# A change to a kernel

A Trainium2 kernel in Tile. Each change is traced through the code before it is run; then its result is given, and at the end why.

## The inputs

From the reference program:

~~~python
D_MODEL = 1024
BATCH = 1
SEQ = 1024
DEPTH = 1
NSA_HEADS = 8
NSA_KV_GROUPS = 2
NSA_HEAD_DIM = 64
CMP_BLOCK = 32
CMP_STRIDE = 16
CMP_HIDDEN = 128
SEL_BLOCK = 64
SEL_TOPK = 8
WINDOW = 512
Q_BLOCK = 128
GLA_HEADS = 4
GLA_DK = 64
GLA_DV = 128
GLA_CHUNK = 64
GLA_LOWRANK = 16
GLA_TAU = 16.0
D_FF = 2816
EPS = 1e-6
NEG_INF = -1e30
FORCE = 1e9
NSA_Q_W = NSA_HEADS * NSA_HEAD_DIM
NSA_KV_W = NSA_KV_GROUPS * NSA_HEAD_DIM
GLA_K_W = GLA_HEADS * GLA_DK
GLA_V_W = GLA_HEADS * GLA_DV
D_MIX = NSA_Q_W + GLA_V_W
IN_SPLITS = (NSA_Q_W, NSA_KV_W, NSA_KV_W, NSA_KV_W, NSA_KV_W, NSA_KV_W, NSA_KV_W, NSA_HEADS * 3, GLA_K_W, GLA_K_W, GLA_V_W, GLA_V_W, GLA_LOWRANK)
D_IN_PROJ = sum(IN_SPLITS)
kernel_name = 'nsa_gla_macaron_hybrid'
_drawn_inputs = setup_inputs
def setup_inputs(seed: int = 0) -> dict:
    key = jax.random.key(seed)
    ks = jax.random.split(key, 24)
    f32 = jnp.float32
    def nrm(k, shape, scale):
        return jax.random.normal(k, shape, f32) * scale
    def gain(k, n):
        return 1.0 + 0.02 * jax.random.normal(k, (DEPTH, n), f32)
    L = DEPTH
    return {
        'x': nrm(ks[0], (BATCH, SEQ, D_MODEL), 1.0),
        'ffn1_norm': gain(ks[1], D_MODEL),
        'ffn1_w_gate': nrm(ks[2], (L, D_MODEL, D_FF), D_MODEL ** -0.5),
        'ffn1_w_up': nrm(ks[3], (L, D_MODEL, D_FF), D_MODEL ** -0.5),
        'ffn1_w_down': nrm(ks[4], (L, D_FF, D_MODEL), D_FF ** -0.5),
        'mix_norm': gain(ks[5], D_MODEL),
        'w_in': nrm(ks[6], (L, D_MODEL, D_IN_PROJ), D_MODEL ** -0.5),
        'nsa_pe_k': nrm(ks[7], (L, CMP_BLOCK, NSA_HEAD_DIM), 0.02),
        'nsa_w1_k': nrm(ks[8], (L, CMP_BLOCK * NSA_HEAD_DIM, CMP_HIDDEN), (CMP_BLOCK * NSA_HEAD_DIM) ** -0.5),
        'nsa_w2_k': nrm(ks[9], (L, CMP_HIDDEN, NSA_HEAD_DIM), CMP_HIDDEN ** -0.5),
        'nsa_pe_v': nrm(ks[10], (L, CMP_BLOCK, NSA_HEAD_DIM), 0.02),
        'nsa_w1_v': nrm(ks[11], (L, CMP_BLOCK * NSA_HEAD_DIM, CMP_HIDDEN), (CMP_BLOCK * NSA_HEAD_DIM) ** -0.5),
        'nsa_w2_v': nrm(ks[12], (L, CMP_HIDDEN, NSA_HEAD_DIM), CMP_HIDDEN ** -0.5),
        'gla_w_a2': nrm(ks[13], (L, GLA_LOWRANK, GLA_K_W), GLA_LOWRANK ** -0.5),
        'gla_b_a': nrm(ks[14], (L, GLA_K_W), 0.1),
        'gla_norm': gain(ks[15], GLA_DV),
        'w_out': nrm(ks[16], (L, D_MIX, D_MODEL), D_MIX ** -0.5),
        'ffn2_norm': gain(ks[17], D_MODEL),
        'ffn2_w_gate': nrm(ks[18], (L, D_MODEL, D_FF), D_MODEL ** -0.5),
        'ffn2_w_up': nrm(ks[19], (L, D_MODEL, D_FF), D_MODEL ** -0.5),
        'ffn2_w_down': nrm(ks[20], (L, D_FF, D_MODEL), D_FF ** -0.5),
        'final_norm': 1.0 + 0.02 * jax.random.normal(ks[21], (D_MODEL,), f32),
    }
def setup_inputs(seed=0):
    import zlib
    import numpy as np
    out = dict(_drawn_inputs(seed))
    spreads = {}
    factors = {'ffn1_norm': 5.148,
     'mix_norm': 3.223,
     'nsa_pe_k': 200.0,
     'nsa_pe_v': 200.0,
     'gla_b_a': 3.404,
     'gla_norm': 21.069,
     'ffn2_norm': 29.276,
     'final_norm': 20.714}
    for name, (base, spread) in spreads.items():
        noise = np.random.default_rng([zlib.crc32(name.encode()), seed]).standard_normal(out[name].shape)
        drawn = base * np.exp(spread * noise) if base else spread * noise
        out[name] = __import__('jax').numpy.asarray(drawn.astype(out[name].dtype))
    for name, factor in factors.items():
        out[name] = (out[name] * factor).astype(out[name].dtype)
    return out
~~~

## The kernel

This version passes the check below. Parts that the changes do not touch are left out, as marked.

~~~python
from contextlib import ExitStack
import concourse.bass as bass
import concourse.tile as tile
from concourse import mybir
F32 = mybir.dt.float32
R32 = mybir.dt.float32r
BF = mybir.dt.bfloat16
I32 = mybir.dt.int32
AF = mybir.ActivationFunctionType
OP = mybir.AluOpType
AX = mybir.AxisListType
PSUM = bass.MemoryType.PSUM
D = 1024
T = 1024
KT = 8
FT = 22
EPS = 1e-6
NEG = -1e30
class Layer:
    def __init__(self, ctx, tc, ins, out, dbg):
        self.ctx, self.tc, self.nc = ctx, tc, tc.nc
        self.ins, self.out, self.dbg = ins, out, dbg
        nc = self.nc
        pool = lambda name, bufs=1, **kw: ctx.enter_context(tc.tile_pool(name=name, bufs=bufs, **kw))
        self.const = pool("const")
        self.ident = self.const.tile([128, 128], F32, name="ident")
        self.ones = self.const.tile([128, 1], F32, name="ones")
        self.gains = self.const.tile([128, 4, KT], F32, name="gains")
        self.mhalf = self.const.tile([128, 4], F32, name="mhalf")
# ... lines 30 to 32 left out
        self.ps = pool("ps", 1, space=PSUM)
# ... lines 34 to 36 left out
        self.side, self.owed, self.turn = [], 0, False
        ctx.enter_context(tc.manual_schedule())
    def tick(self, n=1):
        for _ in range(n):
            self.settle()
            if self.owed and (self.turn or not self.side):
                self.owed -= 1
                self.fetch()
                self.turn = False
            elif self.side:
                self.turn = True
                try:
                    next(self.side[0])
                except StopIteration:
                    self.side.pop(0)
    def drain(self):
        while self.side:
            self.tick()
    def later(self, n):
        self.owed += n
    def weight(self, i):
        while self.wnext <= i:
            self.owed -= 1
            self.fetch()
        if any(w is self.wtile[i] for w, _ in self.wrest):
            self.settle()
        return self.wtile[i]
    def load_consts(self):
        nc = self.nc
        nc.vector.memset(self.ones, 1.0)
        nc.vector.memset(self.mhalf, -0.5)
        nc.gpsimd.dma_start(self.ident, self.ins["c_ident"])
        nc.gpsimd.dma_start(self.gains, self.ins["gains"])
        self.cg = self.const.tile([128, 256], F32, name="cg")
        nc.gpsimd.dma_start(self.cg, self.ins["c_gla"])
        self.gn = self.const.tile([128, 128], F32, name="gn")
        nc.gpsimd.dma_start(self.gn, self.ins["gla_norm"].to_broadcast([128, 128]))
    def open_inner(self, h=[]):
        self.inner = self.inner or ExitStack()
        pool = lambda name, bufs: self.inner.enter_context(self.tc.tile_pool(name=name, bufs=bufs))
        self.ring = [pool(f"w{i}", 2) for i in range(3)]
        hp = pool("hp", 1)
        return h + [hp.tile([128, 2, KT, 512], R32, name=f"h{i}") for i in range(len(h), 2)]
    def open_half(self):
        self.inner = ExitStack()
        hp = self.inner.enter_context(self.tc.tile_pool(name="h0p", bufs=1))
        return [hp.tile([128, 2, KT, 512], R32, name="h0")]
    def close_inner(self):
        self.inner.close()
        self.inner = None
    def pair(self):
        return self.ps.tile([128, 2, 512], F32, name="pair", tag="s", bufs=2)
    def one_bank(self, i):
        return self.ps.tile([128, 512], F32, name="bank", tag=f"b{i}")
    def bank(self):
        self.nbank += 1
        return self.one_bank(self.nbank % 3)
    def split(self, hi, lo, src):
        self.nc.scalar.activation(hi, src, AF.Copy)
        self.nc.vector.tensor_tensor(lo, src, hi.bitcast(F32), OP.subtract)
    def mm3(self, ps, w, x, first, last):
        mm = self.nc.tensor.matmul
        mm(ps, w[0], x[0], start=first, stop=False, skip_group_check=True)
        mm(ps, w[0], x[1], start=False, stop=False, skip_group_check=True)
        mm(ps, w[1], x[0], start=False, stop=last, skip_group_check=True)
    def weights(self, srcs):
        self.wsrc, self.wraw, self.wtile, self.wrest, self.wnext = list(srcs), {}, {}, [], 0
    def raws(self, i):
        for j in range(i, min(i + 3, len(self.wsrc))):
            if j not in self.wraw:
                self.wraw[j] = self.raw.tile([128, 1024], F32, name="raw", tag="raw")
                self.nc.sync.dma_start(self.wraw[j], self.wsrc[j])
    def fetch(self, n=1):
        for _ in range(n):
            i = self.wnext
            if i >= len(self.wsrc):
                return
            self.raws(i)
            w = self.ring[i % 6 // 2].tile([128, 2, 1024], R32, name="w", tag="w")
            self.settle()
            self.nc.scalar.activation(w[:, 0], self.wraw[i], AF.Copy)
            self.wrest.append((w, self.wraw[i]))
            self.wtile[i] = w
            self.wnext += 1
    def settle(self):
        for w, raw in self.wrest:
            self.nc.vector.tensor_tensor(w[:, 1], raw, w[:, 0].bitcast(F32), OP.subtract)
        self.wrest = []
    def squares(self, st, x, half, k, eng):
        nc = self.nc
        ts = slice(half * 512, half * 512 + 512)
        n = st["n"] = st.get("n", 0) + 1
        sq = self.nt.tile([128, 512], F32, name="acc", bufs=1) if n == 1 else self.nt.tile([128, 512], F32, name="sq")
        nc.scalar.activation(sq, x[:, k, ts], AF.Square)
        st.setdefault("sums", []).append(sq)
        if n > 2:
            acc, prev, _ = st["sums"]
            eng.tensor_tensor(acc, acc, prev, OP.add)
            del st["sums"][1]
    def rms(self, st):
# ... lines 137 to 143 left out
        v = self.small.tile([128, 4], F32, name="v")
        nc.vector.tensor_scalar(v, ss, 1.0 / D, EPS, op0=OP.mult, op1=OP.add)
        r = self.small.tile([128, 4], F32, name="r")
# ... lines 147 to 154 left out
    def norm(self, st, x, h, which, half):
# ... lines 156 to 161 left out
        for k in range(KT + 1):
            if rest:
                rest[0].tensor_tensor(*rest[1:], OP.subtract)
            if k < KT:
                hf = self.nt.tile([128, 512], F32, name="hf")
# ... lines 167 to 171 left out
    def ffn(self, x, h, w, post):
        nc, tc = self.nc, self.tc
        with ExitStack() as ctx:
            tmp = ctx.enter_context(tc.tile_pool(name="tmp", bufs=2))
            ap = ctx.enter_context(tc.tile_pool(name="ap", bufs=2))
            NC = FT // 2
            def gidx(c, j):
                return w + (4 * c if c < 2 else 6 * c - 2) + 2 * j
            def didx(c, j):
                return w + (6 * c + 8 if c < NC - 1 else 6 * NC - 2) + j
            def act(c, j, half, a):
                p = self.pair()
                t = tmp.tile([128, 512], F32, name="t")
# ... lines 185 to 195 left out
                self.split(a[:, 0], a[:, 1], t)
            def down(c, a, half, last=False, last_chunk=False):
                ts = slice(half * 512, half * 512 + 512)
                for ot in range(KT):
# ... lines 200 to 214 left out
            for c in range(NC):
                a = {(j, half): ap.tile([128, 2, 512], R32, name=f"a{j}{half}")
# ... lines 217 to 237 left out
    def fm(self, i, cols, h, half):
        p, w = self.bank(), self.weight(i)
        for k in range(KT):
            ks = slice(k * 128, k * 128 + cols)
            self.mm3(p[:cols], (w[:, 0, ks], w[:, 1, ks]), (h[half][:, 0, k], h[half][:, 1, k]),
                     k == 0, k == KT - 1)
            if k % 2:
                self.tick()
        return p
    def tm(self, p, ws, n, h, i, ks=range(KT), first=True, last=True):
# ... lines 248 to 250 left out
        for k in ks:
# ... lines 252 to 258 left out
            if k % 2:
                self.tick()
    def gates_and_decays(self, gsT, gates, la, wa):
        nc = self.nc
        pg = self.pair()[:, 0].rearrange("p (i c) -> p i c", i=8)
# ... lines 264 to 266 left out
        nc.vector.tensor_scalar(gates, gates, 0.5, 0.5, op0=OP.mult, op1=OP.add)
# ... lines 268 to 280 left out
        nc.scalar.activation(la, la, AF.Exp, scale=-1.0)
        yield
        nc.scalar.activation(la, la, AF.Ln, bias=1.0)
# ... lines 284 to 288 left out
    def gla(self, h, qk, la, gv, wr, og_dram, one, work):
        nc, tc, ins = self.nc, self.tc, self.ins
        triu, amask, gn = self.cg[:, :128], self.cg[:, 128:].bitcast(I32), self.gn
        S = [one.tile([128, 2, 256], F32, name=f"S{i}") for i in range(2)]
        A_sb = [one.tile([128, 4, 128], F32, name=f"A{i}") for i in range(2)]
        qz = [one.tile([128, 2, 2, 128], F32, name=f"qz{i}") for i in range(2)]
        for t in S[:1] + A_sb + qz:
            nc.vector.memset(t, 0.0)
        def decay(i):
            ts = slice(i * 128, i * 128 + 128)
            st = D[i] = {"p": self.pair()}
            b = st["p"][:, 0, :256].rearrange("p (a t) -> p a t", a=2)
            for pr in range(2):
                nc.tensor.matmul(b[:, pr], la[:, i, pr * 128:pr * 128 + 128], triu,
                                 start=(pr == 0), stop=(pr == 1), skip_group_check=True)
            return b
        def decay2(i, b):
            ts = slice(i * 128, i * 128 + 128)
            eb = work.tile([128, 2, 128], F32, name="eb", bufs=3)
            nc.scalar.activation(eb, b, AF.Exp)
            ki = work.tile([128, 2, 128], F32, name="ki")
            nc.scalar.activation(ki, b, AF.Exp, scale=-1.0)
            bl = work.tile([128, 4, 1], F32, name="bl")
            b4 = b.rearrange("p a (c t) -> p (a c) t", c=2)
            nc.vector.tensor_copy(bl, b4[:, :, 63:64])
            es = work.tile([128, 4, 64], F32, name="es")
# ... lines 315 to 320 left out
        def decay3(i):
            ts = slice(i * 128, i * 128 + 128)
            for j in range(2):
                s = slice(j * 64, j * 64 + 64)
                nc.gpsimd.tensor_tensor(qz[i % 2][s, :, j], qk[s, 0:2, ts], D[i]["eb"][s], OP.mult)
        def scores(i, p):
            A = p[:, 1].rearrange("p (h t) -> p h t", h=4)
            for pr in range(2):
                nc.tensor.matmul(A[:, 2 * pr:2 * pr + 2], D[i]["ki"][:, pr], qz[i % 2][:, pr],
                                 start=True, stop=True)
            kp = p[:, 0, 256:].rearrange("p (a t) -> p a t", a=2)
            for pr in range(2):
                nc.tensor.transpose(kp[:, pr], D[i]["kst"][:, pr], self.ident)
            return A, kp
        def scores2(i, A, kp):
            am = A_sb[i % 2]
            nc.vector.copy_predicated(am, amask[:, None, :].to_broadcast([128, 4, 128]), A)
            kt = work.tile([128, 2, 128], F32, name="kt")
            nc.scalar.activation(kt, kp, AF.Copy)
            D[i].update(am=am, kt=kt)
        def update(kt, v):
            kv = self.pair().rearrange("p c (a v) -> p c a v", a=2)
            for c in range(2):
                cs = slice(c * 64, c * 64 + 64)
                for pr in range(2):
                    nc.tensor.matmul(kv[:, c, pr], kt[cs, pr], v[cs, pr * 256:pr * 256 + 256],
                                     start=True, stop=True)
            return kv
        def inter(i, c, o, eb, kv):
            cs = slice(c * 64, c * 64 + 64)
            if i or c:
                for hd in range(4):
                    nc.tensor.matmul(o[cs, hd], qz[i % 2][:, hd // 2, hd % 2, cs],
                                     S[c][:, hd // 2, hd % 2 * 128:hd % 2 * 128 + 128],
                                     start=False, stop=(c == 1 and hd == 3), skip_group_check=True)
            if i < 7 or c == 0:
                for pr in range(2):
                    nc.vector.scalar_tensor_tensor(S[1 - c][:, pr], S[c][:, pr],
                                                   eb[:, pr, c * 64 + 63:c * 64 + 64], kv[:, c, pr],
                                                   op0=OP.mult, op1=OP.add)
        def finish(i, o, sg):
            og = self.nt.tile([128, 512], F32, name="acc", bufs=1).rearrange("p (h t) -> p h t", h=4)
            nc.scalar.activation(og, o, AF.Square)
            ss = work.tile([128, 4], F32, name="ss")
            nc.vector.tensor_reduce(ss, og, AX.X, OP.add)
            nc.vector.tensor_scalar(ss, ss, 4.0 / 128, 4.0 * EPS, op0=OP.mult, op1=OP.add)
            nc.gpsimd.tensor_tensor(ss, ss, self.mhalf, OP.pow)
            og = self.nt.tile([128, 512], F32, name="sq").rearrange("p (h t) -> p h t", h=4)
            for hd in range(4):
                nc.vector.scalar_tensor_tensor(og[:, hd], o[:, hd], ss[:, hd:hd + 1], sg[:, hd],
                                               op0=OP.mult, op1=OP.mult)
            return og
        def out(i, og):
            pT = self.one_bank(3)
            for hd in range(4):
                nc.tensor.transpose(pT[:, hd * 128:hd * 128 + 128], og[:, hd], self.ident)
            ot = work.tile([128, 2, 512], R32, name="ot", bufs=1)
            self.split(ot[:, 0], ot[:, 1], pT)
            half, ts = i // 4, slice(i % 4 * 128, i % 4 * 128 + 128)
            for s in range(2):
                nc.sync.dma_start(og_dram[half][:, s, 4:8, ts],
                                  ot[:, s].bitcast(F32).rearrange("p (h t) -> p h t", h=4))
        def lead():
            for i in range(2):
                b = decay(i)
                decay2(i, b)
                yield
                decay3(i)
                yield
                yield
            p = self.pair()
            sc = scores(0, p)
            scores2(0, *sc)
            yield
# ... lines 395 to 397 left out
        for i in range(8):
# ... lines 399 to 420 left out
            sg = work.tile([128, 4, 128], F32, name="sg", bufs=1)
# ... lines 422 to 434 left out
    def compress(self, X, K1c, K2c, Vc, one):
        nc, tc, ins = self.nc, self.tc, self.ins
        kx = one.tile([128, 64], F32, name="kx")
# ... lines 438 to 442 left out
        W = []
        for b in range(2):
            W.append([one.tile([128, 16, 128], F32, name="w1"), one.tile([128, 64], F32, name="w2"),
                      one.tile([128, 16], F32, name="pe")])
# ... lines 447 to 449 left out
        for b, (w1, w2, pe) in enumerate(W):
# ... lines 451 to 460 left out
            pb = one.tile([128, 1], F32, name="pb")
            nc.vector.tensor_copy(pb, p[:, 128:129])
            z = one.tile([128, 126], F32, name="z")
            nc.vector.tensor_scalar(z, p[:, :126], pb, None, op0=OP.add)
            u = one.tile([128, 126], F32, name="u")
# ... lines 466 to 471 left out
            c = one.tile([64, 128], F32, name="c")
# ... lines 473 to 481 left out
            else:
# ... lines 483 to 486 left out
                for g in range(2):
                    s = slice(g * 64, g * 64 + 63)
                    cg = c[:63, g * 64:g * 64 + 64]
                    hi = one.tile([64, 64], R32, name="hi")
# ... lines 491 to 493 left out
    def queries(self, w, q0, h, Q1d, Q2d, K2, masks, st):
        nc, tc, ins = self.nc, self.tc, self.ins
        cm, idb, cs = masks
        kx = st.tile([128, 1024], F32, name="kx")
        nc.sync.dma_start(kx[64:], ins["c_kx"])
        nc.sync.dma_start(cs, ins["c_sel"])
        def fill():
            for b in range(2):
                for g in range(2):
                    if b == 0:
                        nc.gpsimd.tensor_copy(K2[b, g][64:], kx[64:])
                    else:
                        nc.gpsimd.tensor_copy(K2[b, g][64:96], kx[64:96])
                        nc.gpsimd.memset(K2[b, g][96:].bitcast(F32), 0.0)
            ca = st.tile([128, 1024], F32, name="kx")[:, :768]
            nc.sync.dma_start(ca, ins["c_mask"])
            nc.gpsimd.tensor_copy(cm, ca)
            nc.gpsimd.tensor_copy(idb, self.ident)
        for r in range(4):
            for half in range(2):
                p = self.fm(w + r, 128, h, half) if r else q0[half]
                q = st.tile([128, 2, 512], R32, name="q", bufs=2)
                qf = st.tile([128, 512], F32, name="qf", bufs=2)
                nc.scalar.activation(qf, p, AF.Copy, scale=0.125)
                self.split(q[:, 0], q[:, 1], qf)
                bs = slice(half * 4, half * 4 + 4)
                for g in range(2):
                    for dst, part, s in ((Q1d, 0, 0), (Q1d, 64, 1), (Q2d, 0, 0)):
                        nc.sync.dma_start(dst[bs, part:part + 64, r, g].rearrange("b p t -> p b t"),
                                          q[g * 64:g * 64 + 64, s].bitcast(F32).rearrange("p (b t) -> p b t", b=4))
            self.later(1)
            if r == 0:
                fill()
    def keys(self, w, h, K1, K2, V):
        nc = self.nc
        for b in range(2):
# ... lines 530 to 547 left out
    def attention(self, queries, first, K1, K2, V, K1c, K2c, Vc, gates, og_dram, h0, masks):
        nc, tc, ins = self.nc, self.tc, self.ins
        with ExitStack() as ctx:
            pp = ctx.enter_context(tc.tile_pool(name="pp", bufs=6))
            tp = ctx.enter_context(tc.tile_pool(name="tp", bufs=5))
            one = ctx.enter_context(tc.tile_pool(name="one", bufs=1))
            sp = ctx.enter_context(tc.tile_pool(name="sp", bufs=2))
# ... lines 555 to 560 left out
            selT = one.tile([128, 2, 128], F32, name="selT")
            nc.vector.memset(selT, 0.0)
            cnt = [0, 0]
            def tbank():
                cnt[0] += 1
                return self.one_bank(cnt[0] % 2)
            def cmp(b, Q1, Q2, res):
                s = self.one_bank(3).rearrange("p (h n) -> p h n", h=8)
                nc.tensor.matmul(s, idb, mc[:, b, None, :].to_broadcast([128, 8, 64]), start=True, stop=False,
                                 skip_group_check=True)
                for r in range(4):
                    for g in range(2):
                        i = 2 * r + g
                        nc.tensor.matmul(s[:, i], Q1[:, r, g], K1c[:, g], start=False, stop=False,
                                         skip_group_check=True)
                        nc.tensor.matmul(s[:, i], Q2[:, r, g], K2c[:, g], start=False, stop=(i == 7),
                                         skip_group_check=True)
                    yield
                yield
                nm = sp.tile([128, 8], F32, name="nm")
                nc.vector.tensor_reduce(nm, s, AX.X, OP.max)
                yield
                p = sp.tile([128, 8, 64], F32, name="pc", bufs=1)
                nc.vector.tensor_tensor(p, s, nm[:, :, None].to_broadcast([128, 8, 64]), OP.subtract)
                yield
                yield
                nc.scalar.activation(p, p, AF.Exp)
                yield
                yield
                den = sp.tile([128, 8], F32, name="den")
                nc.vector.tensor_reduce(den, p, AX.X, OP.add)
                yield
                nc.vector.reciprocal(den, den)
                if b == 0:
                    nc.vector.tensor_scalar(den, den, valid, None, op0=OP.mult)
                gc = sp.tile([128, 8], F32, name="gc")
                nc.vector.tensor_copy(gc.rearrange("p (r g) -> p r g", g=2),
                                      gates[:, b, :24].rearrange("p (g r c) -> p r g c", g=2, r=4)[:, :, :, 0])
                wide = lambda t: t[:, :, None].to_broadcast([128, 8, 64])
                if b >= 4:
                    nc.gpsimd.tensor_tensor(p, p, wide(den), OP.mult)
                    pg = sp.tile([128, 8, 64], F32, name="pg", bufs=1)
                    nc.gpsimd.tensor_tensor(pg, p, wide(gc), OP.mult)
                    yield
                    yield from select(b, p, Q2)
                else:
                    nc.vector.tensor_tensor(gc, gc, den, OP.mult)
                    pg = p
                    nc.gpsimd.tensor_tensor(pg, p, wide(gc), OP.mult)
                    for _ in range(4):
                        yield
                pT = self.one_bank(3)
                for r in range(4):
                    nc.tensor.transpose(pT[:, r * 128:r * 128 + 128],
                                        pg[:, 2 * r:2 * r + 2].rearrange("p g n -> p (g n)"), self.ident)
                yield
                pt = tp.tile([128, 2, 512], R32, name="pct", tag="pct", bufs=2)
                nc.scalar.activation(pt[:, 0], pT, AF.Copy)
                yield
                nc.vector.tensor_tensor(pt[:, 1], pT, pt[:, 0].bitcast(F32), OP.subtract)
                res["pc"] = pt
            def select(b, p, Q2):
                yield
                ip = sp.tile([128, 2, 16, 4], F32, name="ip", bufs=1)
                pr = p.rearrange("p (r g) n -> p g n r", g=2)
                nc.vector.tensor_reduce(ip.rearrange("p g s f -> p g (s f)"), pr, AX.X, OP.add)
                yield
                im = sp.tile([128, 2, 16], F32, name="im")
                nc.vector.tensor_reduce(im, ip, AX.X, OP.add)
                nc.vector.tensor_tensor(im[:, :, 1:], im[:, :, 1:], ip[:, :, :15, 3], OP.add)
                nc.vector.tensor_tensor(im, im, keep[:, b - 4, None, :].to_broadcast([128, 2, 16]), OP.mult)
                nc.vector.tensor_tensor(im, im, add[:, b - 4, None, :].to_broadcast([128, 2, 16]), OP.add)
                yield
                sel = selT[:, :, 96:112]
                rk = sp.tile([128, 2, 16], F32, name="rk")
                for g in range(2):
                    vi = im[:, g, None, :].to_broadcast([128, 16, 16])
                    vj = im[:, g, :, None].to_broadcast([128, 16, 16])
                    c1 = sp.tile([128, 16, 16], F32, name="c1", bufs=1)
                    c2 = sp.tile([128, 16, 16], F32, name="c2", bufs=1)
                    nc.vector.tensor_tensor(c1, vi, vj, OP.is_equal)
                    yield
                    nc.vector.tensor_tensor(c2, vi, vj, OP.is_gt)
                    nc.gpsimd.tensor_tensor(c1, c1, tri, OP.mult)
                    nc.gpsimd.tensor_tensor(c1, c1, c2, OP.add)
                    yield
                    yield
                    nc.vector.tensor_reduce(rk[:, g], c1, AX.X, OP.add)
                    yield
                nc.vector.tensor_scalar(sel, rk, 7.5, NEG, op0=OP.is_ge, op1=OP.mult)
                for _ in range(4):
                    yield
                sT = self.one_bank(3)
                for g in range(2):
                    nc.tensor.transpose(sT[:, g * 128:g * 128 + 128], selT[:, g], self.ident)
                yield
                for g in range(2):
                    nc.vector.tensor_copy(Q2[96:, :, g],
                                          sT[96:, None, g * 128:g * 128 + 128].to_broadcast([32, 4, 128]))
                    yield
            def soft(b, br, r, g, Q1, Q2):
                lo = max(0, b - 4) if br else 0
                n = (b + 1 - lo) * 128
                nch = 2 if n > 512 else 1
                w = n // nch
                s = self.pair()
                for c in range(nch):
                    k0 = lo * 128 + c * w
                    for q, kk in ((Q1, K1), (Q2, K2)):
                        nc.tensor.matmul(s[:, c, :w], q[:, r, g], kk[br, g][:, k0:k0 + w], start=(q is Q1),
                                         stop=False, skip_group_check=True)
                masks = [(n - 128, md)]
                if br and b >= 4:
                    masks.append((0, mw))
                for m0, m in masks:
                    c = m0 // w
                    o0 = m0 - c * w
                    nc.tensor.matmul(s[:, c, o0:o0 + 128], idb, m, start=False, stop=True, skip_group_check=True)
                sv = s[:, :nch, :w]
                p = pp.tile([128, 640 if br else 1024], F32, name="p", tag=f"p{br}")
                den = sp.tile([128, 1], F32, name="den1", bufs=4)
                nm = sp.tile([128, 1], F32, name="nm1", bufs=4)
                def top():
                    nc.vector.tensor_reduce(nm, sv, AX.XY, OP.max, negate=True)
                def exp():
                    nc.scalar.activation(p[:, :n].rearrange("p (c w) -> p c w", c=nch), sv, AF.Exp, bias=nm,
                                         accum_out=den)
                def scale():
                    hd = g * 4 + r
                    gt = gates[:, b, hd * 3 + 1 + br:hd * 3 + 2 + br]
                    rd = sp.tile([128, 1], F32, name="rd", bufs=4)
                    nc.vector.reciprocal(rd, den)
                    nc.gpsimd.tensor_scalar(p[:, :n], p[:, :n], rd, gt, op0=OP.mult, op1=OP.mult)
                return dict(p=p, lo=lo, nk=n // 128, top=top, exp=exp, scale=scale)
            mm = nc.tensor.matmul
            late, slot = [], [0]
            def flush(keep=0):
                while len(late) > keep:
                    if keep and late[0][0] and ends and ends[-1][1] == slot[0]:
                        return
                    late.pop(0)[1]()
            def tiles(b, br, g, P, st):
                lo, nk = P[0]["lo"], P[0]["nk"]
                def step(k):
                    cnt[0] += 1
                    t = self.one_bank(cnt[0] % 2)
                    for r in range(4):
                        nc.tensor.transpose(t[:, r * 128:r * 128 + 128], P[r]["p"][:, k * 128:k * 128 + 128],
                                            self.ident)
                    yield
                    pt = tp.tile([128, 2, 512], R32, name="pt", tag="pt")
                    nc.scalar.activation(pt[:, 0], t, AF.Copy)
                    yield
                    nc.vector.tensor_tensor(pt[:, 1], t, pt[:, 0].bitcast(F32), OP.subtract)
                    def product():
                        if br and k == 0:
                            st["o", g] = self.one_bank(2)
                            for i in range(2):
                                mm(st["o", g], Vc[:, g], st["pc"][:, i], start=(i == 0), stop=False,
                                   skip_group_check=True)
                        o, v = st["o", g], V[:, lo + k, 2 * br + g]
                        last = not br and k == nk - 1
                        mm(o, v, pt[:, 0], start=False, stop=False, skip_group_check=True)
                        mm(o, v, pt[:, 1], start=False, stop=last, skip_group_check=True)
                        if last:
                            ends.append((collect(b, g, o), slot[0]))
                            next(ends[-1][0])
                    late.append((br and k == 0, product))
                    yield
                return [step(k) for k in range(nk)]
            def collect(b, g, o):
                f = self.nt.tile([128, 512], F32, name="sq")
                nc.scalar.activation(f, o, AF.Copy)
                yield
                lo = self.nt.tile([128, 512], F32, name="hf")[:64]
                nc.scalar.activation(lo, f[64:], AF.Copy)
                yield
                nc.gpsimd.tensor_tensor(lo, f[:64], lo, OP.add)
                yield
                hi = self.nt.tile([128, 512], F32, name="hf")[:64]
                nc.scalar.activation(hi.bitcast(R32), lo, AF.Copy)
                yield
                nc.gpsimd.tensor_tensor(lo.bitcast(R32), lo, hi, OP.subtract)
                half, ts = b // 4, slice(b % 4 * 128, b % 4 * 128 + 128)
                eng = nc.gpsimd if (b, g) == (7, 1) else nc.sync
                for s, t in enumerate((hi, lo)):
                    eng.dma_start(og_dram[half][g * 64:g * 64 + 64, s, 0:4, ts],
                                  t.rearrange("p (r t) -> p r t", r=4))
            ends = []
            LAG = 3
            Q = {b: first[b] for b in range(2)}
            res = {b: {} for b in range(8)}
            self.side.append(cmp(0, *Q[0], res[0]))
            units = [(b, g, br, r) for b in range(8) for g in range(2) for br in (1, 0) for r in range(4)]
            def step_ends():
                for e in list(ends):
                    if next(e[0], ends) is ends:
                        ends.remove(e)
            def scores(n):
                if n >= len(units):
                    return None
                b, g, br, r = units[n]
                if r == 0 and br and g == 0 and b:
                    self.drain()
                    if b < 7:
                        Q[b + 1] = queries(b + 1)
                return soft(b, br, r, g, *Q[b])
            work, done, prev, P = [], [], None, {}
            nxt = scores(0)
            for n, (b, g, br, r) in enumerate(units):
                cur, slot[0] = nxt, n
                for d in done:
                    d[0] += 1
                if done and done[0][0] > LAG:
                    work += done.pop(0)[1]
                    quota, owed = len(work) / 4, 0.5
                take = []
                if work:
                    owed += quota
                    take = [work.pop(0) for _ in range(min(int(owed), len(work)))]
                    owed -= len(take)
                def side():
                    if b < 7:
                        self.tick()
                cur["top"]()
                if prev:
                    prev["scale"]()
                for t in 2 * take[:2]:
                    next(t)
                cur["exp"]()
                side()
                for t in take[:2]:
# ... lines 793 to 802 left out
                step_ends()
                P.setdefault((b, g, br), []).append(cur)
                if r == 3:
                    done.append([0, tiles(b, br, g, P[b, g, br], res[b])])
                if b < 7:
                    if br and r == 2 and g == 0:
                        self.side.append(cmp(b + 1, *Q[b + 1], res[b + 1]))
                if (b, g, br, r) == (7, 0, 1, 0):
                    self.weights(self.wproj)
                    self.raws(0)
                if (b, g, br, r) == (5, 0, 1, 0):
                    for s in range(2):
                        for k in range(0, KT, 4):
                            nc.gpsimd.dma_start(h0[:, s, k:k + 4], og_dram[0][:, s, k:k + 4])
            prev["scale"]()
            for _, d in done:
                work += d
            for t in work:
                for _ in t:
                    pass
                flush(2)
                step_ends()
            flush()
        return step_ends, ends
    def mixer(self, x, h, w, free_x, new_x):
        nc, tc, ins = self.nc, self.tc, self.ins
        xs = self.xs
        Q1d = self.dram.tile([8, 128, 4, 2, 128], F32, name="Q1d")
        Q2d = self.dram.tile([8, 64, 4, 2, 128], F32, name="Q2d")
        og = [self.dram.tile([128, 2, KT, 512], F32, name=f"og{i}") for i in range(2)]
        gates, K1c, K2c, Vc = self.gates, self.K1c, self.K2c, self.Vc
        with ExitStack() as c2:
            gp = c2.enter_context(tc.tile_pool(name="gp", bufs=1))
            la = gp.tile([128, 8, 256], F32, name="la")
            qk = gp.tile([128, 4, T], F32, name="qk")
            with ExitStack() as c1:
                one = c1.enter_context(tc.tile_pool(name="one", bufs=1))
                gsT = one.tile([64, T], F32, name="gsT")
                unit = one.tile([64, 1], F32, name="unit")
                nc.gpsimd.dma_start(unit, ins["c_unit"])
                X = [one.tile([128, 2, 512], F32, name=f"X{b}") for b in range(2)]
                def ev(i, half, p):
                    ts = slice(half * 512, half * 512 + 512)
                    if i == 0:
                        nc.scalar.activation(gsT[:, ts], p[:64], AF.Identity, bias=unit)
                    elif i > 2:
                        nc.scalar.activation(qk[:, i - 3, ts], p, AF.Copy, scale=0.125 if i < 5 else 1.0)
                    else:
                        p2 = p.rearrange("p (t e) -> p t e", e=2)
                        for g in range(2):
                            for e in range(2):
                                f = nc.vector.tensor_copy if e else nc.scalar.copy
                                f(X[i - 1][e * 64:e * 64 + 64, g, half * 256:half * 256 + 256],
                                  p2[g * 64:g * 64 + 64, :, e])
                for half in range(2):
                    if half:
                        self.drain()
                    for i in range(3 if half else 5):
                        ev(i, half, self.fm(w + i, 64 if i == 0 else 128, h, half))
                        if half:
                            self.later(1)
                free_x()
                cp = c1.enter_context(tc.tile_pool(name="cp", bufs=2))
                wa = cp.tile([32, 256], F32, name="wa", bufs=1)
                nc.gpsimd.dma_start(wa, ins["w_a2"])
                comp = self.compress(X, K1c, K2c, Vc, cp)
                next(comp)
                self.side += [self.gates_and_decays(gsT, gates, la, wa), comp]
                for i, half in ((3, 1), (4, 1), (5, 0), (5, 1), (6, 0), (6, 1)):
                    ev(i, half, self.fm(w + i, 128, h, half))
# ... lines 873 to 875 left out
            gq = c2.enter_context(tc.tile_pool(name="gq", bufs=1))
            work = c2.enter_context(tc.tile_pool(name="work", bufs=2))
            gv = gq.tile([128, 8, 512], F32, name="gv")
            gla = self.gla(h, qk, la, gv, w + 11, og, gq, work)
            next(gla)
            for i in range(8):
# ... lines 882 to 888 left out
            for half in range(2):
                self.nbank = 2 * half + 1
                q0.append(self.fm(w + 15, 128, h, half))
            for _ in gla:
                pass
        with ExitStack() as c3:
            kp = c3.enter_context(tc.tile_pool(name="kp", bufs=1, side="right"))
            K1 = {(b, g): kp.tile([128, T], R32, name=f"K1{b}{g}") for b in range(2) for g in range(2)}
            K2 = {(b, g): kp.tile([128, T], R32, name=f"K2{b}{g}") for b in range(2) for g in range(2)}
            vp = c3.enter_context(tc.tile_pool(name="vp", bufs=1, side="right"))
            V = vp.tile([128, 8, 4, 128], R32, name="V")
            cm = vp.tile([128, 768], BF, name="cm")
            idb = vp.tile([128, 128], BF, name="idb")
            cs = vp.tile([128, 4 * 32 + 256 + 1], F32, name="cs")
            masks = cm, idb, cs
            with tc.tile_pool(name="st", bufs=1, side="right") as st:
                self.queries(w + 15, q0, h, Q1d, Q2d, K2, masks, st)
            qp = c3.enter_context(tc.tile_pool(name="qp", bufs=2, side="right"))
            def queries(b):
                Q1 = qp.tile([128, 4, 2, 128], R32, name="Q1")
                Q2 = qp.tile([128, 4, 2, 128], R32, name="Q2")
                nc.gpsimd.dma_start(Q1, Q1d[b])
                nc.gpsimd.dma_start(Q2[:64], Q2d[b])
                nc.gpsimd.dma_start(Q2[64:], ins["c_qx"][b])
                return Q1, Q2
# ... lines 914 to 936 left out
    def dump(self, name, t):
        if name in self.dbg:
            self.nc.sync.dma_start(self.dbg[name], t)
    def run(self, ffn=True):
        nc, tc, ins = self.nc, self.tc, self.ins
        st = [None]
        def new_x():
            st[0] = ExitStack()
            p = st[0].enter_context(tc.tile_pool(name="xp", bufs=1, side="right"))
            return p.tile([128, KT, T], F32, name="x")
        def free_x():
            st[0].close()
        def order(w):
            r = [w[f, m] for f in range(4) for m in range(2)]
            for c in range(FT // 2 - 1):
                r += [w[2 * c + j, 2] for j in range(2)]
                if c + 2 < FT // 2:
                    r += [w[2 * c + 4 + j, m] for j in range(2) for m in range(2)]
            return r + [w[FT - 2, 2], w[FT - 1, 2]]
        self.gates = self.const.tile([128, 8, 32], F32, name="gates")
        self.K1c = self.const.tile([128, 2, 64], R32, name="K1c")
        self.K2c = self.const.tile([128, 2, 64], R32, name="K2c")
        self.Vc = self.const.tile([128, 2, 128], R32, name="Vc")
# ... lines 960 to 973 left out
        def first(half):
            for k in range(KT):
                self.squares(ns[half], x, half, k, nc.vector)
                yield
            self.fetch(2)
            yield from self.norm(ns[half], x, h, 0, half)
# ... lines 980 to 984 left out
        self.xs = self.dram.tile([128, KT, T], F32, name="xs")
        def post(half, ot):
            self.squares(ns2[half], x, half, ot, nc.gpsimd if half else nc.vector)
            if ot % 4 == 3:
                ts, ks = slice(half * 512, half * 512 + 512), slice(ot - 3, ot + 1)
                nc.sync.dma_start(self.xs[:, ks, ts], x[:, ks, ts])
            if ot == KT - 1:
                self.drain()
                self.side.append(self.norm(ns2[half], x, h, 1, half))
# ... lines 994 to 1009 left out
        def finish(half):
            ts = slice(half * 512, half * 512 + 512)
            yield from self.rms(ns4[half])
            for k in range(KT):
                nc.vector.scalar_tensor_tensor(x[:, k, ts], x[:, k, ts], self.gains[:, 3, k:k + 1],
                                               ns4[half]["rb"], op0=OP.mult, op1=OP.mult)
                nc.sync.dma_start(self.out[:, k, ts], x[:, k, ts])
                if k % 2:
                    yield
        def post2(half, ot):
            self.squares(ns4[half], x, half, ot, nc.vector)
            if ot == KT - 1:
                self.side.append(finish(half))
# ... lines 1023 to 1026 left out
def build(tc, ins, out, dbg=None, **kw):
    with ExitStack() as ctx:
        Layer(ctx, tc, ins, out, dbg or {}).run(**kw)
# ... lines 1030 to 1042 left out
    at = dict(q=0, kc=512, vc=640, ks=768, vs=896, kw=1024, vw=1152, gn=1280, gq=1304, gk=1560, gv=1816,
              gr=2328, ga=2840)
# ... lines 1045 to 1049 left out
    tiles = [feat(np.concatenate([col("ga", 0, 16), zero(16), col("gn", 0, 24), zero(72)], 1))]
# ... lines 1051 to 1077 left out
    same = (i[:, None] <= i[None]) & (i[:, None] // 64 == i[None] // 64)
# ... lines 1079 to 1111 left out
def kernel(**inputs):
# ... lines 1113 to 1117 left out
    for name, a in pack(inputs).items():
        arrays[f"in_{name}_dram"] = a
        ins[name] = nc.dram_tensor(f"in_{name}_dram", a.shape, mybir.dt.from_np(a.dtype),
                                   kind="ExternalInput").ap()
    out = nc.dram_tensor("out_0_dram", (128, KT, T), F32, kind="ExternalOutput").ap()
# ... lines 1123 to 1128 left out
~~~

## The check

Each version is built for the chip and then run in the instruction-level simulator with its race detector on. The run must end, and the outputs must be finite and agree with the reference within bounds. A version can fail by a data race, a semaphore race, a deadlock, NaN or inf, wrong values, a read of memory that it has not written, or a refusal by the build. The simulator fills memory that was never written with NaN and refuses most reads of bytes that still belong to an earlier tile. Tile gives a tile its slot at its first write; tiles of one tag take their slots in the order in which the code first writes them, while other ready work may be reordered; a deadlock over slots is found when the kernel is built.

## Change 1, to the kernel above

~~~diff
--- before.py
+++ after.py
@@ -658,40 +658,51 @@
                     nc.vector.tensor_copy(Q2[96:, :, g],
                                           sT[96:, None, g * 128:g * 128 + 128].to_broadcast([32, 4, 128]))
                     yield
-            def soft(b, br, r, g, Q1, Q2):
+            def soft(b, br, rs, g, Q1, Q2):
                 lo = max(0, b - 4) if br else 0
                 n = (b + 1 - lo) * 128
+                nr = len(rs)
                 nch = 2 if n > 512 else 1
                 w = n // nch
                 s = self.pair()
-                for c in range(nch):
-                    k0 = lo * 128 + c * w
-                    for q, kk in ((Q1, K1), (Q2, K2)):
-                        nc.tensor.matmul(s[:, c, :w], q[:, r, g], kk[br, g][:, k0:k0 + w], start=(q is Q1),
-                                         stop=False, skip_group_check=True)
-                masks = [(n - 128, md)]
-                if br and b >= 4:
-                    masks.append((0, mw))
-                for m0, m in masks:
-                    c = m0 // w
-                    o0 = m0 - c * w
-                    nc.tensor.matmul(s[:, c, o0:o0 + 128], idb, m, start=False, stop=True, skip_group_check=True)
-                sv = s[:, :nch, :w]
-                p = pp.tile([128, 640 if br else 1024], F32, name="p", tag=f"p{br}")
-                den = sp.tile([128, 1], F32, name="den1", bufs=4)
-                nm = sp.tile([128, 1], F32, name="nm1", bufs=4)
+                for i, r in enumerate(rs):
+                    for c in range(nch):
+                        k0 = lo * 128 + c * w
+                        for q, kk in ((Q1, K1), (Q2, K2)):
+                            nc.tensor.matmul(s[:, i + c, :w], q[:, r, g], kk[br, g][:, k0:k0 + w], start=(q is Q1),
+                                             stop=False, skip_group_check=True)
+                    masks = [(n - 128, md)]
+                    if br and b >= 4:
+                        masks.append((0, mw))
+                    for m0, m in masks:
+                        c = i + m0 // w
+                        o0 = m0 % w
+                        nc.tensor.matmul(s[:, c, o0:o0 + 128], idb, m, start=False, stop=True, skip_group_check=True)
+                sv = s[:, :nr * nch, :w]
+                if nr * n > 640:
+                    p = pp.tile([128, 1024], F32, name="p", tag="p0")
+                else:
+                    p = pp.tile([128, 640], F32, name="p", tag="p1")
+                p = p[:, :nr * n].rearrange("p (r n) -> p r n", r=nr)
+                den = sp.tile([128, 2], F32, name="den1", bufs=4)
+                nm = sp.tile([128, 2], F32, name="nm1", bufs=4)
                 def top():
-                    nc.vector.tensor_reduce(nm, sv, AX.XY, OP.max, negate=True)
+                    if nr == 1:
+                        nc.vector.tensor_reduce(nm[:, :1], sv, AX.XY, OP.max, negate=True)
+                    else:
+                        nc.vector.tensor_reduce(nm, sv, AX.X, OP.max, negate=True)
                 def exp():
-                    nc.scalar.activation(p[:, :n].rearrange("p (c w) -> p c w", c=nch), sv, AF.Exp, bias=nm,
-                                         accum_out=den)
+                    for i in range(nr):
+                        nc.scalar.activation(p[:, i].rearrange("p (c w) -> p c w", c=nch), sv[:, i * nch:i * nch + nch],
+                                             AF.Exp, bias=nm[:, i:i + 1], accum_out=den[:, i:i + 1])
                 def scale():
-                    hd = g * 4 + r
-                    gt = gates[:, b, hd * 3 + 1 + br:hd * 3 + 2 + br]
-                    rd = sp.tile([128, 1], F32, name="rd", bufs=4)
-                    nc.vector.reciprocal(rd, den)
-                    nc.gpsimd.tensor_scalar(p[:, :n], p[:, :n], rd, gt, op0=OP.mult, op1=OP.mult)
-                return dict(p=p, lo=lo, nk=n // 128, top=top, exp=exp, scale=scale)
+                    rd = sp.tile([128, 2], F32, name="rd", bufs=4)
+                    nc.vector.reciprocal(rd[:, :nr], den[:, :nr])
+                    for i, r in enumerate(rs):
+                        hd = g * 4 + r
+                        gt = gates[:, b, hd * 3 + 1 + br:hd * 3 + 2 + br]
+                        nc.gpsimd.tensor_scalar(p[:, i], p[:, i], rd[:, i:i + 1], gt, op0=OP.mult, op1=OP.mult)
+                return dict(p=[p[:, i] for i in range(nr)], lo=lo, nk=n // 128, top=top, exp=exp, scale=scale)
             mm = nc.tensor.matmul
             late, slot = [], [0]
             def flush(keep=0):
@@ -701,11 +712,12 @@
                     late.pop(0)[1]()
             def tiles(b, br, g, P, st):
                 lo, nk = P[0]["lo"], P[0]["nk"]
+                heads = [p for u in P for p in u["p"]]
                 def step(k):
                     cnt[0] += 1
                     t = self.one_bank(cnt[0] % 2)
                     for r in range(4):
-                        nc.tensor.transpose(t[:, r * 128:r * 128 + 128], P[r]["p"][:, k * 128:k * 128 + 128],
+                        nc.tensor.transpose(t[:, r * 128:r * 128 + 128], heads[r][:, k * 128:k * 128 + 128],
                                             self.ident)
                     yield
                     pt = tp.tile([128, 2, 512], R32, name="pt", tag="pt")
@@ -751,7 +763,8 @@
             Q = {b: first[b] for b in range(2)}
             res = {b: {} for b in range(8)}
             self.side.append(cmp(0, *Q[0], res[0]))
-            units = [(b, g, br, r) for b in range(8) for g in range(2) for br in (1, 0) for r in range(4)]
+            units = [(b, g, br, rs) for b in range(8) for g in range(2) for br in (1, 0)
+                     for rs in (((0, 1), (2, 3)) if b < 4 else ((0,), (1,), (2,), (3,)))]
             def step_ends():
                 for e in list(ends):
                     if next(e[0], ends) is ends:
@@ -759,21 +772,21 @@
             def scores(n):
                 if n >= len(units):
                     return None
-                b, g, br, r = units[n]
-                if r == 0 and br and g == 0 and b:
+                b, g, br, rs = units[n]
+                if rs[0] == 0 and br and g == 0 and b:
                     self.drain()
                     if b < 7:
                         Q[b + 1] = queries(b + 1)
-                return soft(b, br, r, g, *Q[b])
+                return soft(b, br, rs, g, *Q[b])
             work, done, prev, P = [], [], None, {}
             nxt = scores(0)
-            for n, (b, g, br, r) in enumerate(units):
+            for n, (b, g, br, rs) in enumerate(units):
                 cur, slot[0] = nxt, n
                 for d in done:
                     d[0] += 1
                 if done and done[0][0] > LAG:
                     work += done.pop(0)[1]
-                    quota, owed = len(work) / 4, 0.5
+                    quota, owed = len(work) * len(rs) / 4, 0.5
                 take = []
                 if work:
                     owed += quota
@@ -781,7 +794,7 @@
                     owed -= len(take)
                 def side():
                     if b < 7:
-                        self.tick()
+                        self.tick(len(rs))
                 cur["top"]()
                 if prev:
                     prev["scale"]()
@@ -802,15 +815,15 @@
                 prev = cur
                 step_ends()
                 P.setdefault((b, g, br), []).append(cur)
-                if r == 3:
+                if rs[-1] == 3:
                     done.append([0, tiles(b, br, g, P[b, g, br], res[b])])
                 if b < 7:
-                    if br and r == 2 and g == 0:
+                    if br and 2 in rs and g == 0:
                         self.side.append(cmp(b + 1, *Q[b + 1], res[b + 1]))
-                if (b, g, br, r) == (7, 0, 1, 0):
+                if (b, g, br, rs[0]) == (7, 0, 1, 0):
                     self.weights(self.wproj)
                     self.raws(0)
-                if (b, g, br, r) == (5, 0, 1, 0):
+                if (b, g, br, rs[0]) == (5, 0, 1, 0):
                     for s in range(2):
                         for k in range(0, KT, 4):
                             nc.gpsimd.dma_start(h0[:, s, k:k + 4], og_dram[0][:, s, k:k + 4])
~~~

### Trace

1. Hunks, in order.
 - `soft` signature and head: `r` becomes a tuple `rs`, `nr = len(rs)`; one `pair()` tile (tag `s`, bufs 2).
 - Score loop: PSUM index becomes `s[:, i + c, :w]`; the mask column becomes `o0 = m0 % w`.
 - `p` allocation: tag chosen by `nr * n > 640` (`p0`, 1024 wide) or not (`p1`, 640 wide), no longer by `br`. Pool `pp`, bufs 6 per tag.
 - `den`, `nm`, `rd` grow to `[128, 2]`; `exp` and `scale` loop over heads; `p` is returned as a list of views.
 - `tiles`: `heads` flattens the views for the transposes.
 - `units`: pairs for `b < 4`, singles for `b >= 4`.
 - `scores`, quota, `side`, `done`, the `cmp` append and the two DMA triggers follow `rs`.

2. PSUM shapes. Pairs occur only for `b < 4`, where n is at most 512, so `nch = 1` and `i + c` is 0 or 1: one bank per head. For singles, `i = 0` and c is 0 or 1, as before. With b = 7, br = 0: n = 1024, w = 512, `m0 = 896` gives c = 1 and o0 = 384. With b = 4: n = 640, w = 320, `m0 = 512` gives c = 1 and o0 = 192, ending at 320. Each bank's first K1 product has `start=True`, and the two heads sit in different banks, so one start does not clear the other's bits. This closes on the Trainium skill's PSUM page: the zero region is one 2 KiB bank.

3. Reductions and views. For nr = 2, `sv` is [128, 2, w] and `AX.X` fills both columns of `nm`; for nr = 1 only `nm[:, :1]` is written, and `exp` reads only `nm[:, 0:1]`. `reciprocal(rd[:, :nr], den[:, :nr])` reads only accumulated columns. `p[:, i]` is [128, n]; its split by `nch` matches `sv[:, i * nch:i * nch + nch]`. The GpSimd `tensor_scalar` has SBUF operands only. No unwritten byte is read here.

4. Head order. `P` holds units (0,1),(2,3) or four singles, so `heads[r]` is head r, and `scale` uses `hd = g * 4 + r`. Values match the four transposes.

5. Side work. `cmp(0)` now gets two ticks per `side()` call in a paired unit. The first tiles are taken at unit 5, after five paired units, against unit 7 before; hence more ticks precede the first `st["pc"]` read. The `cmp(b+1)` append with `2 in rs` falls on the group's second unit, and `drain()` still precedes the next block's scores. Lines 793 to 802 are left out; the diff does not change them.

6. Slots of tag `p1`, b = 0 and 1 (units 0 to 15). Sizes are 256 and 512, so all go to `p1`. Unit 6 is the seventh tile and needs unit 0's slot. Group (0,1) joins `done` at unit 1, counts 1, 2, 3, 4 over units 2 to 5, and exceeds `LAG = 3` at unit 5. There nk = 1, quota = 0.5, owed = 1.0: its one step is taken at unit 5, before unit 6's exp. Unit 14 needs unit 8: group (8,9) is popped at 13, quota 1, one step at 13 and one at 14; at 14 the `next(t)` calls precede `cur["exp"]()`. Closed for these.

7. Tag `p0`, b = 2 and 3 (units 16 to 31). Unit 22 needs unit 16; group (16,17) is popped at 21 with 3 steps and quota 1.5: two at 21, one at 22, before the exp. Unit 30 needs unit 24; group (24,25) is popped at 29 with 4 steps and quota 2: two at 29, two at 30, again before the exp. Closed.

8. b = 4, units 32 onward, singles. br = 1: lo = 0, n = 640. br = 0: n = 5 * 128 = 640 as well. `nr * n > 640` is false for both, so both branches take `p1`; before the change br = 0 took `p0`. Units 32 to 35 (br 1) and 36, 37 (br 0) fill all six slots. Earlier `p1` tiles are long finished, group (14,15) having been popped at 19. Unit 38 is the seventh and needs unit 32's slot.

9. When is unit 32's tile finished? Its group joins `done` at the end of unit 35 and counts 1, 2, 3 at units 36, 37, 38, then 4 at unit 39. `if done and done[0][0] > LAG` therefore first admits it at unit 39. With 5 steps, each transposing a slice of `heads[0]`, it finishes only around unit 42. Could the tiles taken at unit 38 be unit 32's? No: `work` at 35 holds two steps left from (28,29) and four from (30,31); quota 1.5 takes 2, 1, 2, 1 through unit 38, all from b = 3.

10. Does the late release block, or only delay? `exp` of unit 38 is the first write of the seventh tile and sits on ScalarE. The releasing transposes are emitted from unit 39 on. They alternate `one_bank(cnt[0] % 2)`, one buffer each, so step 2 needs step 0's bank emptied, which includes `nc.scalar.activation(pt[:, 0], t, AF.Copy)` on ScalarE, after the blocked exp. The Trainium skill's TensorE page gives ScalarE a strict FIFO. Five steps cannot pass through two banks, so exp 38 waits on copies behind itself. Could reordering lift the copies ahead? `ctx.enter_context(tc.manual_schedule())` points to the written order being kept, so an escape is unlikely.

11. Remaining places. From b = 5, br = 0 has n = 768 or more and returns to `p0`. The `(5, 0, 1, 0)` and `(7, 0, 1, 0)` triggers still match single units once.

12. Weighing: arithmetic, PSUM layout and head order hold. The forecast fault is the slot cycle at b = 4, g = 0, br = 0, third head: seven live `p1` tiles against six slots, with the release one unit later in code and behind the same ScalarE queue. It depends on no data and should be found as a deadlock while the kernel is built.

Verdict before the run: it deadlocks (chance of passing: 4 in 100).

### Result

The version deadlocked.

~~~text
DeadlockException: Deadlock detected!
Tile p_8338 (needed by I-8360, InstActivation from kernel.py::696) is waiting for a slot of tag 'p1' of pool 'pp' (bufs=6); all of that tag's slots are held by p_8123, p_8161, p_8191, p_8216, p_8258, p_8300.
Tile pair_8394 (needed by I-8395, InstMatmult from kernel.py::672) is waiting for a slot of tag 's' of pool 'ps' (bufs=2); all of that tag's slots are held by pair_8332, pair_8362.
If the tiles on a line above must be live at the same time, raise bufs= for their tag or give some of them another tag.
  line 1136, in kernel: with tile.TileContext(nc) as tc:
~~~

## Trying a fix

Steps 8 to 10 found it: p_8338 is unit 38's tile, the six p_ holders are units 32 to 37, and pair_8394 merely waits behind the two blocked pairs. The size test must again send the single-head br = 0 tiles of b = 4 to p0.

~~~diff
--- before.py
+++ after.py
@@ -680,5 +680,5 @@
                         nc.tensor.matmul(s[:, c, o0:o0 + 128], idb, m, start=False, stop=True, skip_group_check=True)
                 sv = s[:, :nr * nch, :w]
-                if nr * n > 640:
+                if nr * n > 640 or b >= 4 and not br:
                     p = pp.tile([128, 1024], F32, name="p", tag="p0")
                 else:
~~~

Units 36 to 39 move to p0, whose slots come from units 26 to 29, all transposed by unit 35. On p1, unit 42 needs unit 32, whose five steps run from 39 to 42, before that exp. On p0, unit 46 needs unit 36, finished likewise at 46. No space is added. Later blocks keep the old rhythm; the remaining risk is a fault in the left-out loop lines that this deadlock hid. Chance of passing: 88 in 100.

The patched version passed the check.

The pass confirms the cure: the slot cycle is gone, and nothing shows behind it, though the patched version was not run on a chip. The br = 0 tiles of b = 4 return to `p0`; pairing stays, and only the size-based tag for those tiles is given up. "merely waits" is too weak: that TensorE wait likely also holds back later transposes of unit 32, by left-out lines. Lowering `LAG` alone was not tried: even at 0, by the printed quota, unit 32's last step would come at unit 39, after unit 38's exp in the code.

## Why change 1 failed

The rule that decides it: the seventh tile of a tag with `bufs=6` may be first written only after the last reader of one of the six tiles that hold the slots (here the first tile's), so that reader must not depend on work queued behind that write. It follows from the allocation line and the result. Before the change `tag=f"p{br}"` kept the two branches in separate slots, so at b = 4 `br = 0` tiles never competed with the `br = 1` tiles.

On a chip. The build stops while the instructions are being ordered, so no program exists and nothing reaches a chip.

The trace in hindsight. The forecast was right. Steps 8 and 9 decided it, and the takes 2, 1, 2, 1 recount correctly.

Step 5 is false: "against unit 7 before". The group was popped at 7, but owed was 0.75 and `int(owed)` took none; the first take was at unit 8. Its comparison still holds, on the printed calls: ten ticks against eight. Its "falls on the group's second unit" holds only for the paired blocks, b < 4; for b = 4 to 6 the `cmp(b+1)` append falls on the third unit, as before.

Step 12 is false: "the release one unit later in code". Only admission is one unit later; the last step is at 42, four units later.

Step 10's ScalarE chain is consistent, but the message also shows a TensorE wait on tag `s`, which the trace missed. Its "unlikely" on reordering was a guess, settled by the result.

To carry over. When a change picks a pool tag by size instead of by role, test the sizes at the threshold and count, unit by unit, how many tiles of each tag are live before the first one's last reader is issued. Where the count exceeds `bufs`, ask whether that reader itself stands behind the waiting write on its engine or depends on work behind it; if neither, the write only waits.
